# A change to a kernel

A Trainium2 kernel in raw Bass. Each change is traced through the code before it is run; then its result is given, and at the end why.

## The inputs

From the reference program:

~~~python
D_MODEL = 1024
BATCH = 1
SEQ = 1024
DEPTH = 2
DEC_BATCH = 1
DEC_SEQ = 64
PAST_LEN = 512
CHUNK = 64
WIDTH_A = 512
WIDTH_B = 512
MIX_WIDTH = WIDTH_A + WIDTH_B
SSM_GROUP_CH = 16
SSM_GROUPS = WIDTH_A // SSM_GROUP_CH
SSM_STATE = 64
POOL_WINDOWS = (2, 4, 8, 16)
POOL_GROUPS = len(POOL_WINDOWS)
POOL_GROUP_CH = WIDTH_B // POOL_GROUPS
POOL_HIST = max(POOL_WINDOWS) - 1
D_FF = 4 * D_MODEL
RMS_EPS = 1e-5
DT_MIN = 1e-3
DT_MAX = 1e-1
kernel_name = "s5_pool_hybrid_stream_step"
_drawn_inputs = setup_inputs
def setup_inputs(seed: int = 0) -> dict:
    key = jax.random.key(seed)
    ks = jax.random.split(key, 24)
    f32 = jnp.float32
    nrm = lambda k, s, sc: jax.random.normal(k, s, f32) * sc
    n_idx = jnp.arange(SSM_STATE, dtype=f32)
    lam_re = -0.5 + 0.01 * jax.random.normal(ks[5], (DEPTH, SSM_GROUPS, SSM_STATE), f32)
    lam_im = math.pi * n_idx[None, None, :] + 0.01 * jax.random.normal(ks[6], (DEPTH, SSM_GROUPS, SSM_STATE), f32)
    log_dt = jax.random.uniform(ks[7], (DEPTH, SSM_GROUPS), f32, math.log(DT_MIN), math.log(DT_MAX))
    return {
        "x_prompt": nrm(ks[0], (BATCH, SEQ, D_MODEL), 1.0),
        "x_sample": nrm(ks[1], (DEC_BATCH, DEC_SEQ, D_MODEL), 1.0),
        "state_ssm_re": nrm(ks[2], (DEPTH, DEC_BATCH, SSM_GROUPS, SSM_STATE), 0.1),
        "state_ssm_im": nrm(ks[3], (DEPTH, DEC_BATCH, SSM_GROUPS, SSM_STATE), 0.1),
        "state_pool": nrm(ks[4], (DEPTH, DEC_BATCH, POOL_HIST, WIDTH_B), 1.0),
        "g_mix": 1.0 + nrm(ks[8], (DEPTH, D_MODEL), 0.02),
        "g_ffn": 1.0 + nrm(ks[9], (DEPTH, D_MODEL), 0.02),
        "w_in": nrm(ks[10], (DEPTH, D_MODEL, MIX_WIDTH), D_MODEL ** -0.5),
        "ssm_lambda_re": lam_re,
        "ssm_lambda_im": lam_im,
        "ssm_log_dt": log_dt,
        "ssm_b_re": nrm(ks[11], (DEPTH, SSM_GROUPS, SSM_STATE, SSM_GROUP_CH), (2 * SSM_GROUP_CH) ** -0.5),
        "ssm_b_im": nrm(ks[12], (DEPTH, SSM_GROUPS, SSM_STATE, SSM_GROUP_CH), (2 * SSM_GROUP_CH) ** -0.5),
        "ssm_c_re": nrm(ks[13], (DEPTH, SSM_GROUPS, SSM_GROUP_CH, SSM_STATE), (2 * SSM_STATE) ** -0.5),
        "ssm_c_im": nrm(ks[14], (DEPTH, SSM_GROUPS, SSM_GROUP_CH, SSM_STATE), (2 * SSM_STATE) ** -0.5),
        "ssm_d": nrm(ks[15], (DEPTH, WIDTH_A), 1.0),
        "w_glu": nrm(ks[16], (DEPTH, WIDTH_A, WIDTH_A), WIDTH_A ** -0.5),
        "w_pool": nrm(ks[17], (DEPTH, POOL_GROUPS, POOL_GROUP_CH, POOL_GROUP_CH), POOL_GROUP_CH ** -0.5),
        "pool_scale": 1.0 + nrm(ks[18], (DEPTH, WIDTH_B), 0.05),
        "w_out": nrm(ks[19], (DEPTH, MIX_WIDTH, D_MODEL), MIX_WIDTH ** -0.5),
        "w_ff1": nrm(ks[20], (DEPTH, D_MODEL, D_FF), D_MODEL ** -0.5),
        "w_ff2": nrm(ks[21], (DEPTH, D_FF, D_MODEL), D_FF ** -0.5),
        "g_final": 1.0 + nrm(ks[22], (D_MODEL,), 0.02),
    }
def setup_inputs(seed=0):
    import zlib
    import numpy as np
    out = dict(_drawn_inputs(seed))
    spreads = {}
    factors = {'ssm_lambda_re': 3.14, 'ssm_c_re': 3.127, 'ssm_c_im': 3.169, 'g_final': 2.815}
    for name, (base, spread) in spreads.items():
        noise = np.random.default_rng([zlib.crc32(name.encode()), seed]).standard_normal(out[name].shape)
        drawn = base * np.exp(spread * noise) if base else spread * noise
        out[name] = __import__('jax').numpy.asarray(drawn.astype(out[name].dtype))
    for name, factor in factors.items():
        out[name] = (out[name] * factor).astype(out[name].dtype)
    return out
~~~

## The kernel

This version passes the check below. Parts that the changes do not touch are left out, as marked.

~~~python
from contextlib import ExitStack
import numpy as np
import concourse.bass as bass
from concourse import mybir
F32 = mybir.dt.float32
F32R = mybir.dt.float32r
ALU = mybir.AluOpType
ACT = mybir.ActivationFunctionType
P = 128
DM = 1024
LAYERS = 2
SEQ, DSEQ = 1024, 64
BLK = 8
JP, JS = SEQ // BLK, DSEQ // BLK
J = JP + JS
JW = J + 1
T = BLK * J
KD = DM // P
KA = 4
DFF = 4 * DM
GROUPS, CH, ST = 32, 16, 64
GP = GROUPS // 2
EPS = 1e-5
CHUNKS = ((0, 3), (3, 6), (6, 8))
WIDE = 3 * J
B_WIN, B_WOB, B_GLU, B_WOA, B_FF = 0, 8, 12, 14, 18
# ... lines 27 to 31 left out
NM = 17
C_LRE, C_LIM, C_LDT = 0, 16, 32
C_M = 48
C_BRE = C_M + NM * GP
# ... lines 36 to 48 left out
def small_numbers():
    order = []
    def sums(phase):
        order.extend(("sum", phase, c) for c in range(3))
    def turns(l, q):
        order.extend(("turn", l, q, ri) for ri in range(2))
    def kernels(l, q):
# ... lines 56 to 61 stand in the diff
        if t < 6:
            turns(0, t - 2)
        if t in KERNEL_AFTER:
            kernels(0, KERNEL_AFTER[t])
    sums(1)
# ... lines 67 to 75 left out
def hybrid_trunk(nc, x_in, w_blocks, w_pool, prep_in, gain0, layer_in, dstate_in,
# ... lines 77 to 84 left out
    SM = small_numbers()
    with ExitStack() as ctx:
        base = ((nc.sbuf_base + 31) // 32) * 32
        words = (nc.sbuf_usable_end - base) // 4
        def at(name, offset, shape, dt=F32):
            assert offset + int(np.prod(shape[1:])) <= words, name
            return nc.alloc_sbuf_tensor_at(name, list(shape), dt, offset=base + 4 * offset)
        def sem(name):
            return ctx.enter_context(nc.semaphore(name))
# ... lines 94 to 103 left out
        H = KD * T
# ... lines 105 to 108 left out
        cy = at("carry_weights", 2 * H, [P, GP, 2, P])
        kin = at("intra_weights", 2 * H + 4096, [P, GROUPS, P])
        G = 3 * H
        ghi = at("hidden_high", G, [P, KA, T], F32R)
        glo = at("hidden_low", G + 4352, [P, KA, T], F32R)
        ublk = at("u_blocks", G, [P, GROUPS, J])
# ... lines 115 to 125 left out
        class Prep:
            def __init__(self, l):
# ... lines 128 to 132 left out
                self.pp = here("prep_in", [P, C_HIST])
                self.pwr = here("power_re", [P, NM, GP])
                self.pwi = here("power_im", [P, NM, GP])
                self.bbr = here("bbar_re", [P, GP, CH])
                self.bbi = here("bbar_im", [P, GP, CH])
                self.nci = here("minus_c_im", [P, GP, CH])
                self.phase = here("phasor", [P, 2, GP])
                self.diag = here("d_diagonal", [CH, 8, CH][:1] + [8 * CH])
                if l == 0:
                    z = E
                    self.rot_tmp = at("rot_products_0", o, [P, 2, 512])
                    self.yq = at("y_quarter_0", o, [P, 2, 4, BLK + 1, CH])
                    self.xq, self.bt = xq0, stage0
                    self.pt = at("prep_products_0", 4480, [P, 2, 576])
                    self.kst = at("k_stage_0", A + 2176, [CH, 2, 4, P])
                    self.rot = rot
                    assert o + 1152 <= E + 8448
                else:
                    z = o
                    self.rot = at("rotations_1", o, [P, 2, 2, GP // 2, J])
                    self.rot_tmp = at("rot_products_1", o + 4352, [P, 2, 512])
# ... lines 154 to 167 left out
        A = R + 6144
        rms = at("rms", A, [P, T])
        late = at("dve_products_late", A, [P, 4, 4 * J])
        tr = at("work_r", A + 1088, [P, T])
        ts = at("work_s", A + 2176, [P, T])
        S = A + 3264
        ones = at("ones", S, [P, P])
# ... lines 175 to 177 left out
        eps_col = at("epsilon", S + 176, [P, 1])
        dd = at("d_and_init", S + 184, [P, ND])
        prep_of = [Prep(l) for l in range(LAYERS)]
        ps = [ctx.enter_context(nc.psum_tensor(f"tile{i}", [P, 3, 512], F32)) for i in range(2)]
        sm = [ctx.enter_context(nc.psum_tensor(f"small{i}", [P, 512], F32)) for i in range(2)]
# ... lines 183 to 187 left out
        small_done = sem("small_done")
        small_free = sem("small_free")
        carry_done = sem("carry_done")
        carry_free = sem("carry_free")
# ... lines 192 to 199 stand in the diff
        x_kept = sem("x_kept_s")
        rstd = sem("rstd")
        ones_set = sem("ones_set")
        dve = sem("dve_step")
        pp_in = sem("pp_in")
# ... lines 205 to 213 left out
        y_quart = sem("y_quart")
# ... lines 215 to 220 left out
        cy_out = sem("cy_out")
# ... lines 222 to 234 left out
        st_v = sem("st_v")
# ... lines 236 to 265 left out
            return l * NT + T_FF + 12 * cc + m
        def ff2_tile(l, cc, m):
# ... lines 268 to 274 stand in the diff
            def fetch(b):
                l, n = divmod(b, NB)
                if b > 1:
                    sp.wait_ge(wlo_made, b - 1)
                cc, n = divmod(n - B_FF, 8)
                if cc < 0 or n < KA:
                    src = w_blocks[b if cc < 0 else l * NB + B_FF + 16 * (cc // 2) + KA * (cc % 2) + n]
                    sp.dma_start(raw[:, b % 2, :], src).then_inc(raw_landed[b % 2], 16)
# ... lines 283 to 288 left out
            def store_u(l, q):
                sp.wait_ge(tile_free, l * NT + q + 1 + 2)
                sp.dma_start(ua_dram[q * P:(q + 1) * P].rearrange("a t j -> a (t j)"),
                             (tr, ts)[q % 2][:, :]).then_inc(ua_out, 16)
            def turn_u(l, q):
                sp.wait_ge(ua_out, 16 * (KA * l + q + 1))
                for tau in range(BLK):
                    sp.dma_start(ublk[CH * tau:CH * tau + CH, 8 * q:8 * q + 8, :],
                                 ua_dram[q * P:(q + 1) * P, tau, :].rearrange("(g c) j -> c g j", c=CH)
# ... lines 298 to 308 stand in the diff
                for b in range(2, B_FF + 2):
                    if 4 <= b < 8:
                        store_u(l, b - 4)
                    fetch(LB + b)
                    if b == 3:
                        sp.wait_ge(h_made, l * 16 + 8)
                        sp.dma_start(lp[:, :], layer_in[l]).then_inc(lp_in, 16)
                        sp.dma_start(ph[:, :], prep_in[l, :, C_HIST:NPP]).then_inc(ph_in, 16)
                        if l:
                            sp.wait_ge(x_kept, 16 * KD)
                        sp.dma_start(wp[:, :, :].rearrange("p k d -> p (k d)"), w_pool[l]).then_inc(wp_in, 16)
                    if 4 <= b < 8:
                        turn_u(l, b - 4)
                    if b == B_GLU + 1:
                        for q in range(4):
                            sp.wait_ge(ya_out[q], 16 * BLK * (l + 1))
                            sp.dma_start(ya[:, q, :], ya_dram[q * P:(q + 1) * P].rearrange("a t j -> a (t j)")
                                         ).then_inc(ya_in[q], 16)
                for b in range(B_FF + 2, NB + 2):
                    if LB + b < LAYERS * NB:
                        fetch(LB + b)
                    if l == 0 and b == B_FF + 2:
# ... lines 331 to 337 stand in the diff
                        sp.wait_ge(k_out, 256)
                        sp.dma_start(rot[:, :, :, :, :].rearrange("p h i g j -> p (h i g j)"), rot_dram).then_inc(rot_in, 16)
                        sp.dma_start(bt_all[:, :, :, :], bt_dram).then_inc(bt_in, 16)
        @block.tensor
        def _(pe):
            def products(tile, slot, col, k, xh, xl, first, last):
                for n, (wt, xt) in enumerate(((whi, xh), (whi, xl), (wlo, xh))):
                    lhs = wt[:, slot, col * P:(col + 1) * P]
                    for c, (a, b) in enumerate(CHUNKS):
                        mm = pe.matmul(ps[tile][:, c, 0:(b - a) * J], lhs, xt[:, k, a * J:b * J],
                                       start=(first and n == 0), stop=(last and n == 2))
                return mm
            def product(tile, slot, col0, n_k, xh, xl, ready=None, backwards=False):
                order = list(range(n_k))[::-1] if backwards else list(range(n_k))
                for k in order:
                    if ready:
                        ready(k)
                    mm = products(tile, slot, col0 + k, k, xh, xl, k == order[0], k == order[-1])
                mm.then_inc(tile_done, 1)
# ... lines 357 to 360 left out
            def small_at(n):
                pe.wait_ge(small_free, n + 1)
                return sm[n % 2]
# ... lines 364 to 378 stand in the diff
                for ri in range(2):
                    out = small_at(SM["turn", l, q, ri])
                    for g in range(4):
                        mm = pe.transpose(out[:, g * P:(g + 1) * P],
                                          d.xq[:, ri, g, :, :].rearrange("p t c -> p (t c)"),
                                          d.pp[:, C_ID:C_ID + P])
                    mm.then_inc(small_done, 1)
# ... lines 386 to 400 stand in the diff
                    pe.wait_ge(small_free, SM["turn", 0, q, 1] + 1 + 2)
                elif q == 0:
                    pe.wait_ge(bt_in, 16)
                for g in range(4):
# ... lines 405 to 412 stand in the diff
                    mm.then_inc(small_done, 1)
            pe.wait_ge(ones_set, 1)
            for l in range(LAYERS):
                LB, LT = l * NB, l * NT
                for t in range(KD):
                    tile_at(LT + t)
                    block_at(LB + t)
# ... lines 420 to 435 stand in the diff
                            drives(0, t - 3)
                        if 2 <= t < 6:
# ... lines 438 to 440 left out
                    elif 2 <= t < 6:
                        drives(1, t - 2)
                pe.wait_ge(wp_in, 16 * (l + 1))
                for i in range(KA):
# ... lines 445 to 447 left out
                    for c, (a, b) in enumerate(CHUNKS):
                        out = ps[i % 2][:, c, 0:(b - a) * J].rearrange("p (t j) -> p t j", j=J)
                        pe.matmul(out[:, :, 0:JP], wp[:, k, :], ub[:, k, a:b, 2:2 + JP], start=True, stop=True)
                        mm = pe.matmul(out[:, :, JP:J], wp[:, k, :], ub[:, k, a:b, JP + 4:J + 4],
                                       start=True, stop=True)
                    mm.then_inc(tile_done, 1)
# ... lines 454 to 458 left out
                def wob(n):
                    half_tile(B_WOB, T_WOB, n, ybh, ybl, None if n else
                              lambda k: pe.wait_ge(tile_free, LT + T_POOL + KA - k + 2), True)
                def carry(q):
                    if q == 0:
                        pe.wait_ge(small_free, SM["drive", l, GP - 1] + 1 + 2)
                        if l == 0:
                            pe.wait_ge(small_free, SM["kernel", 0, 3, 1] + 1 + 2)
# ... lines 467 to 499 stand in the diff
                    carry(2)
                    wob(4)
                    carry(3)
                    for n in range(5, 8):
                        wob(n)
# ... lines 505 to 508 left out
                pe.wait_ge(carry_free, l * GP + GP)
# ... lines 510 to 546 left out
        def _(act):
            act.sem_inc(small_free, 2)
# ... lines 549 to 555 left out
            def finish(m, phase, gain, keep):
                if m > 2:
                    act.wait_ge(sq_added, 7 * (phase - 1) + m - 2)
                dst = (tr, ts)[m % 2] if m else rms
                act.activation(dst[:, :], x[:, m, :], ACT.Square).then_inc(sq_made, 1)
                if gain is not None:
                    act.activation(hhi[:, m, :], x[:, m, :], ACT.Copy, scale=gain[:, m:m + 1]).then_inc(hhi_made, 1)
# ... lines 563 to 574 stand in the diff
                    act.activation(rms[:, a * J:b * J], sm[n % 2][:, 0:(b - a) * J], ACT.Sqrt,
                                   scale=1.0 / DM, bias=eps_col[:, :]).then_inc(small_free, 1)
            def turns(l, q):
                d = prep_of[l]
                if l == 0 and q:
                    act.wait_ge(small_done, SM["drive", 0, 4 * q - 1] + 1)
# ... lines 581 to 585 left out
                for ri in range(2):
                    n = SM["turn", l, q, ri]
                    act.wait_ge(small_done, n + 1)
                    act.activation(d.bt[:, :, ri, :], sm[n % 2][:, :].rearrange("p (g n) -> p g n", n=P),
                                   ACT.Copy).then_inc(small_free, 1)
            def kernels(l, q):
# ... lines 592 to 596 left out
                for gl in range(2):
                    n = SM["kernel", l, q, gl]
                    act.wait_ge(small_done, n + 1)
                    act.activation(d.kst[:, gl, :, :], sm[n % 2][0:CH, :].rearrange("p (g n) -> p g n", n=P),
                                   ACT.Copy).then_inc(small_free, 1)
            def drives(l, q):
                for g in range(4 * q, 4 * q + 4):
                    n = SM["drive", l, g]
                    act.wait_ge(small_done, n + 1)
                    act.activation(w[:, g, :, 0:J], sm[n % 2][:, 0:2 * J].rearrange("p (r j) -> p r j", j=J),
                                   ACT.Copy).then_inc(small_free, 1)
            def exponents(l):
                d = prep_of[l]
                act.wait_ge(pp_in, 16 * (l + 1))
                act.activation(d.q[:, 0, :], d.pp[:, C_LDT:C_LDT + GP], ACT.Exp).then_inc(prep_a, 1)
            def sines(l):
# ... lines 613 to 616 left out
                act.activation(d.k[:, :, :], d.r[:, :, :], ACT.Sin, scale=0.5).then_inc(prep_a, 1)
# ... lines 618 to 622 left out
            for m in range(KD):
                act.wait_ge(x_in_s[m], 16)
                act.activation(hhi[:, m, :], x[:, m, :], ACT.Copy, scale=g0[:, m:m + 1]).then_inc(hhi_made, 1)
# ... lines 626 to 633 stand in the diff
                LB, LT = l * NB, l * NT
                for t in range(KD):
# ... lines 636 to 657 left out
                def wob_ahead(i):
                    ahead(LB + B_WOB + i + 2, LT + T_WOB + 2 * i + 1)
                def carried(q):
                    for u in range(4 * q, 4 * q + 4):
                        act.wait_ge(carry_done, l * GP + u + 1)
                        g = 2 * (u - u % 2) + u % 2
                        act.activation(ublk[:, g:g + 3:2, :], sm[u % 2][:, 0:2 * J].rearrange("p (n j) -> p n j", j=J),
                                       ACT.Copy).then_inc(carry_free, 1)
                    act.wait_ge(carry_free, l * GP + 4 * q + 4)
                    for tau in range(BLK):
                        act.dma_start(ya_dram[q * P:(q + 1) * P, tau, :].rearrange("(g c) j -> c g j", c=CH),
                                      ublk[CH * tau:CH * tau + CH, 8 * q:8 * q + 8, :]).then_inc(ya_out[q], 16)
# ... lines 670 to 697 stand in the diff
                    for pt_, out in halves(ps[m % 2], (tr, ts)[m % 2][:, :]):
                        ins = act.activation(out, pt_, ACT.Sigmoid)
# ... lines 700 to 710 left out
                for cc in range(NC):
                    for m in range(KA):
                        n = ff1_tile(l, cc, m)
                        act.wait_ge(tile_free, n + 1 + 2)
                        act.activation(ghi[:, m, :], tr[:, :], ACT.Square).then_inc(ghi_made, 1)
# ... lines 716 to 743 left out
        def _(v):
# ... lines 745 to 755 left out
                                    ALU.subtract).then_inc(wlo_made, 1)
            def low_h(m, n, gain):
# ... lines 758 to 769 stand in the diff
                return ap.unsqueeze(1).broadcast_to([P, n, GP])
            def angles(l):
                d = prep_of[l]
                lre, lim = d.pp[:, C_LRE:C_LRE + GP], d.pp[:, C_LIM:C_LIM + GP]
                ms = d.pp[:, C_M:C_M + NM * GP].rearrange("p (m g) -> p m g", g=GP)
# ... lines 775 to 793 left out
            def discretised(l):
# ... lines 795 to 827 left out
                t0, t1 = (a[:, :, :].rearrange("p m g -> p (m g)")[:, 0:256].rearrange("p (g c) -> p g c", c=CH)
                          for a in (d.th, d.k))
                tt(d.bbr[:, :, :], qr, br, ALU.mult)
                tt(t0, qi, bi, ALU.mult)
                tt(d.bbi[:, :, :], qr, bi, ALU.mult)
                tt(t1, qi, br, ALU.mult)
                step.wait()
                tt(d.bbr[:, :, :], d.bbr[:, :, :], t0, ALU.subtract)
                tt(d.bbi[:, :, :], d.bbi[:, :, :], t1, ALU.add)
                v.tensor_scalar(d.nci[:, :, :], d.pp[:, C_CIM:C_CIM + 256].rearrange("p (g c) -> p g c", c=CH),
                                -1.0, None, ALU.mult).then_inc(tables_made, 1)
                step.wait()
                v.wait_ge(tables_made, l + 1)
            def doubled(l, n, h):
                d = prep_of[l]
                r = d.rot[:, h]
                nh = 2 if h == slice(0, 2) else 1
                r = d.rot if nh == 2 else d.rot[:, h:h + 1]
                t0, t1 = (d.rot_tmp[:, i, 0:nh * 8 * n].rearrange("p (h g j) -> p h g j", h=nh, j=n) for i in range(2))
                fr, fi = (r[:, :, i, :, n - 1:n].broadcast_to([P, nh, 8, n]) for i in range(2))
                sr, si = (r[:, :, i, :, 0:n] for i in range(2))
                for ri, (a, b, op) in enumerate(((sr, si, ALU.subtract), (si, sr, ALU.add))):
                    step.wait()
                    tt(t0, a, fr, ALU.mult)
                    tt(t1, b, fi, ALU.mult)
                    step.wait()
                    tt(r[:, :, ri, :, n:2 * n], t0, t1, op)
            def rotations(l, piece):
                d = prep_of[l]
                if piece == 0:
                    step.wait()
                    for i in range(2):
                        step(v.tensor_copy(d.rot[:, :, i, :, 0:1],
                                           d.phase[:, i, :].rearrange("p (h g) -> p h g", h=2).unsqueeze(3)))
                    for n in (1, 2, 4, 8):
                        for h in range(2):
                            doubled(l, n, h)
                elif piece == 1:
                    for n in (16, 32):
                        for h in range(2):
                            doubled(l, n, h)
                else:
                    h = piece - 2
                    doubled(l, 64, h)
                    step.wait()
                    for i in range(2):
                        ins = v.tensor_copy(d.rot[:, h, i, :, JP:J], d.rot[:, h, i, :, 0:JS])
                        if i:
                            ins.then_inc(rot_made, 1)
                        else:
                            step(ins)
            def drive_weights(l, q):
                d = prep_of[l]
                if q:
                    v.wait_ge(small_done, SM["turn", l, q - 1, 1] + 1)
                if l and q == 0:
                    v.wait_ge(rot_out, 16)
                pr, pi = (t[:, 0:BLK, 4 * q:4 * q + 4].rearrange("p m g -> p g m").unsqueeze(3)
                          .broadcast_to([P, 4, BLK, CH]) for t in (d.pwr, d.pwi))
                br, bi = (t[:, 4 * q:4 * q + 4, :].unsqueeze(2).broadcast_to([P, 4, BLK, CH]) for t in (d.bbr, d.bbi))
                t0, t1 = (d.pt[:, i, 0:512].rearrange("p (g m c) -> p g m c", m=BLK, c=CH) for i in range(2))
                step.wait()
                tt(t0, pr, br, ALU.mult)
                tt(t1, pi, bi, ALU.mult)
                step.wait()
                tt(d.xq[:, 0, :, :, :], t0, t1, ALU.subtract)
                step.wait()
                tt(t0, pr, bi, ALU.mult)
                tt(t1, pi, br, ALU.mult)
                step.wait()
                v.tensor_tensor(d.xq[:, 1, :, :, :], t0, t1, ALU.add).then_inc(x_quart, 1)
                v.wait_ge(x_quart, l * 4 + q + 1)
            def carry_weights(l, q):
                d = prep_of[l]
                if q:
                    v.wait_ge(small_done, SM["kernel", l, q - 1, 1] + 1)
                    v.wait_ge(cy_out, 32 * (l * 4 + q))
                cr = d.pp[:, C_CRE:C_CRE + 256].rearrange("p (g c) -> p g c", c=CH)
                ci = d.pp[:, C_CIM:C_CIM + 256].rearrange("p (g c) -> p g c", c=CH)
                pr, pi = (t[:, BLK:2 * BLK + 1, 4 * q:4 * q + 4].rearrange("p m g -> p g m").unsqueeze(3)
                          .broadcast_to([P, 4, BLK + 1, CH]) for t in (d.pwr, d.pwi))
                t0, t1 = (d.pt[:, i, :].rearrange("p (g m c) -> p g m c", m=BLK + 1, c=CH) for i in range(2))
                ab = [[t[:, 4 * q:4 * q + 4, :].unsqueeze(2).broadcast_to([P, 4, BLK + 1, CH]) for t in pair]
                      for pair in ((cr, ci), (d.nci, cr))]
                step.wait()
                tt(t0, pr, ab[0][0], ALU.mult)
                tt(t1, pi, ab[0][1], ALU.mult)
                step.wait()
                tt(d.yq[:, 0, :, :, :], t0, t1, ALU.subtract)
                step.wait()
                tt(t0, pr, ab[1][0], ALU.mult)
                tt(t1, pi, ab[1][1], ALU.mult)
                step.wait()
                v.tensor_tensor(d.yq[:, 1, :, :, :], t0, t1, ALU.subtract).then_inc(y_quart, 1)
                v.wait_ge(y_quart, l * 4 + q + 1)
            def fix_kernel(l, q):
# ... lines 924 to 932 left out
                v.wait_ge(small_free, SM["kernel", l, q, 1] + 1 + 2)
# ... lines 934 to 973 left out
            def pre(l, q, tmp=scratch):
                v.wait_ge(small_free, SM["drive", l, 4 * q + 3] + 1 + 2)
                if l and q == 0:
                    v.wait_ge(rot_in, 16)
                if l == 0 and q % 2 == 0:
                    v.wait_ge(rot_made, q // 2 + 1)
                turned(q, -1, 0, tmp)
            def scan(l, q):
                if q == 0:
                    v.wait_ge(dd_in, 16 * (l + 1))
                step.wait()
                for g in range(4 * q, 4 * q + 4):
                    for ri in range(2):
                        step(v.tensor_tensor_scan(w[:, g, ri, 0:JP], rmag[:, g:g + 1].to_broadcast([P, JP]),
                                                  w[:, g, ri, 0:JP], 0.0, ALU.mult, ALU.add))
                        step(v.tensor_tensor_scan(w[:, g, ri, JP:J], rmag[:, g:g + 1].to_broadcast([P, JS]),
                                                  w[:, g, ri, JP:J], dd[:, D_INIT + ri * GP + g:D_INIT + ri * GP + g + 1],
                                                  ALU.mult, ALU.add))
            def post(l, q, tmp=late):
                turned(q, 1, 1, tmp)
                step.wait()
                g = slice(4 * q, 4 * q + 4)
                for s, j in enumerate((JP, J)):
                    step(v.tensor_copy(fin[:, s, :, g], w[:, g, :, j].rearrange("p g r -> p r g")))
                step.wait()
                step(v.memset(w[:, g, :, 0:1], 0.0))
                v.tensor_copy(w[:, g, :, JP],
                              dd[:, D_INIT:D_INIT + 2 * GP].rearrange("p (r g) -> p g r", r=2)[:, g, :]).then_inc(st_v, 1)
                v.wait_ge(st_v, l * 4 + q + 1)
                step.wait()
            v.memset(eps_col[:, :], EPS)
            v.memset(ones[:, :], 1.0).then_inc(ones_set, 1)
            v.memset(zero[:, :], 0.0).then_inc(zero_set, 1)
            angles(0)
            split_lo(0)
            v.wait_ge(const_in, 16)
# ... lines 1010 to 1020 stand in the diff
                    v.wait_ge(tile_done, LT + t + 1)
                    if t >= 2:
                        v.wait_ge(ua_out, 16 * (KA * l + t - 1))
                    for pt_, out, r in halves(ps[t % 2], (tr, ts)[t % 2][:, :], (rms[:, :],)):
# ... lines 1025 to 1027 left out
                def win_b(t):
                    k = KD - 1 - t
                    v.wait_ge(tile_done, LT + t + 1)
                    if l == 0 and t == KD - 1:
                        v.wait_ge(small_done, SM["turn", 0, 3, 1] + 1)
# ... lines 1033 to 1057 left out
                def add_to_x(n, m):
                    v.wait_ge(tile_done, n + 1)
                    for pt_, xt in halves(ps[n % 2], x[:, m, :]):
                        ins = v.tensor_tensor(xt, pt_, xt, ALU.add)
                    ins.then_inc(tile_free, 1)
                def wob(m):
                    v.wait_ge(x_back[m], 16 * (l + 1))
                    add_to_x(LT + T_WOB + m, m)
                    if m % 2 and m < 7:
                        split_lo(LB + B_WOB + m // 2 + 2)
# ... lines 1068 to 1076 stand in the diff
                    carry_weights(0, 0)
                    win_a(3)
                    drive_weights(0, 2)
# ... lines 1080 to 1087 stand in the diff
                    fix_kernel(0, 1)
                    pooled(0, 3)
                    win_b(6)
                    carry_weights(0, 3)
# ... lines 1092 to 1095 left out
                    fix_kernel(0, 3)
                    pooled(0, 0)
# ... lines 1098 to 1118 stand in the diff
                    win_a(0)
                    win_a(1)
                    win_a(2)
                    pre(1, 0)
                    scan(1, 0)
                    post(1, 0, scratch)
# ... lines 1125 to 1153 left out
                for m in range(KA):
                    v.wait_ge(sig_made, l * KA + m + 1)
                    v.tensor_tensor(ya[:, m, :], ya[:, m, :], (tr, ts)[m % 2][:, :], ALU.mult).then_inc(tile_free, 1)
# ... lines 1157 to 1166 left out
                for cc in range(NC):
                    for m in range(KA):
# ... lines 1169 to 1174 left out
                        v.tensor_tensor(ts[:, :], tr[:, :], tr[:, :], ALU.mult).then_inc(sq_v, 1)
                        split_lo(ff_block(l, cc, m) + 2)
                        h = (l * NC + cc) * KA + m + 1
                        v.wait_ge(sq_v, h)
# ... lines 1179 to 1195 stand in the diff
                        if m % 2:
                            split_lo(ff_block(l, cc, KA + m // 2) + 2)
                        if l == 0 and m == 6 and cc in PREP_CHUNKS:
                            fix_kernel(1, PREP_CHUNKS[cc])
# ... lines 1200 to 1206 left out
        def _(pool):
            def add_squares(phase):
                for m in range(1, KD):
                    pool.wait_ge(sq_made, 8 * phase + m + 1)
                    if m > 1:
                        pool.wait_ge(sq_added, 7 * (phase - 1) + m - 1)
                    pool.tensor_tensor(rms[:, :], rms[:, :], (tr, ts)[m % 2][:, :], ALU.add).then_inc(sq_added, 1)
# ... lines 1214 to 1217 left out
            def drive_weights_out(q):
                pool.wait_ge(small_free, SM["turn", 1, q, 1] + 1 + 2)
                pool.dma_start(bt_dram[:, 4 * q:4 * q + 4, :, :], prep_of[1].bt[:, :, :, :]).then_inc(bt_out, 16)
# ... lines 1221 to 1226 left out
            def kernels_out(l, q):
                pool.wait_ge(k_fixed, l * 4 + q + 1)
                for gl in range(2):
                    pool.dma_start(k_dram[l, :, 8 * q + gl:8 * q + 8:2, 112:240],
                                   prep_of[l].kst[:, gl, :, :]).then_inc(k_out, 16)
# ... lines 1232 to 1234 left out
            def carry_in(l):
                pool.wait_ge(tile_done, l * NT + KD)
                pool.wait_ge(cy_out, 128 * (l + 1))
                pool.dma_start(cy[:, :, :, :], cy_dram[l]).then_inc(cy_in, 16)
# ... lines 1239 to 1289 left out
def kernel(**inputs):
# ... lines 1291 to 1340 left out
    outs = {"y_t": (KD, P, T), "pool_t": (LAYERS, P, 128), "ssm_t": (LAYERS, P, 64)}
# ... lines 1342 to 1352 left out
~~~

## The check

Each version is built for the chip and then run in the instruction-level simulator with its race detector on. The run must end, and the outputs must be finite and agree with the reference within bounds. A version can fail by a data race, a semaphore race, a deadlock, NaN or inf, wrong values, a read of memory that it has not written, or a refusal by the build. The simulator fills memory that was never written with NaN and refuses most reads of bytes that still belong to an earlier tile.

## Change 1, to the kernel above

~~~diff
--- before.py
+++ after.py
@@ -56,6 +56,7 @@
         order.extend(("kernel", l, q, gl) for gl in range(2))
     def drives(l, q):
         order.extend(("drive", l, 4 * q + g) for g in range(4))
+    sums(0)
     for t in range(2, 8):
         if 3 <= t < 7:
             drives(0, t - 3)
@@ -192,8 +193,7 @@
         const_in = sem("const_in")
         x_in_s = [sem(f"x_in{i}") for i in range(KD)]
         sq_made = sem("sq_made")
-        sq_summed = sem("sq_summed")
-        roots_made = sem("roots_made")
+        first_added = sem("first_added")
         sq_added = sem("sq_added")
         hhi_made = sem("hhi_made")
         h_made = sem("h_made")
@@ -268,7 +268,7 @@
             return l * NT + T_FF + 12 * cc + KA + m
         def ff_block(l, cc, n):
             return l * NB + B_FF + 8 * cc + n
-        PREP_CHUNKS = {cc: cc - 1 for cc in range(1, 5)}
+        PREP_CHUNKS = {cc: cc - 2 for cc in range(2, 6)}
         block = ctx.enter_context(nc.Block())
         @block.sync
         def _(sp):
@@ -298,11 +298,14 @@
                                  ).then_inc(ublk_in[q], 16)
             def load_prep(l):
                 sp.dma_start(prep_of[l].pp[:, 0:C_BRE], prep_in[l, :, 0:C_BRE]).then_inc(pp_in, 16)
+                load_more(l)
+            def load_more(l):
                 sp.dma_start(prep_of[l].pp[:, C_BRE:], prep_in[l, :, C_BRE:C_HIST]).then_inc(bc_in, 16)
                 sp.dma_start(dd[:, :], dstate_in[l]).then_inc(dd_in, 16)
             sp.dma_start(g0[:, :], gain0).then_inc(const_in, 16)
-            load_prep(0)
+            sp.dma_start(prep_of[0].pp[:, 0:C_BRE], prep_in[0, :, 0:C_BRE]).then_inc(pp_in, 16)
             fetch(0)
+            load_more(0)
             fetch(1)
             for l in range(LAYERS):
                 LB, LT = l * NB, l * NT
@@ -331,7 +334,7 @@
                         sp.wait_ge(zlo_made, KA)
                         sp.wait_ge(st_v, 4)
                         load_prep(1)
-                    if l == 0 and b == B_FF + 8 * 6:
+                    if l == 0 and b == B_FF + 8 * 6 + 3:
                         sp.wait_ge(rot_out, 16)
                         sp.wait_ge(bt_out, 64)
                         sp.wait_ge(cy_out, 256)
@@ -364,15 +367,12 @@
             def sum_part(phase, c):
                 a, b = CHUNKS[c]
                 out = small_at(SM["sum", phase, c])
-                pe.wait_ge(sq_added, 7 * phase)
+                if phase:
+                    pe.wait_ge(sq_added, 7 * phase)
+                else:
+                    pe.wait_ge(first_added, KD - 1)
                 pe.matmul(out[:, 0:(b - a) * J], ones[:, :], rms[:, a * J:b * J],
                           start=True, stop=True).then_inc(small_done, 1)
-            def summed(m):
-                pe.wait_ge(sq_made, m + 1)
-                for c, (a, b) in enumerate(CHUNKS):
-                    mm = pe.matmul(ps[1][:, c, 0:(b - a) * J], ones[:, :], (rms, tr, ts)[m % 3][:, a * J:b * J],
-                                   start=(m == 0), stop=(m == KD - 1))
-                mm.then_inc(sq_summed, 1)
             def turns(l, q):
                 d = prep_of[l]
                 pe.wait_ge(x_quart, l * 4 + q + 1)
@@ -386,15 +386,16 @@
             def kernels(l, q):
                 d = prep_of[l]
                 pe.wait_ge(y_quart, l * 4 + q + 1)
-                for gl in range(2):
-                    out = small_at(SM["kernel", l, q, gl])
-                    rows = slice(ST * gl, ST * gl + ST)
-                    for g in range(4):
-                        for ri, b in enumerate((d.bbr, d.bbi)):
-                            mm = pe.matmul(out[0:CH, g * P:(g + 1) * P], b[rows, 4 * q + g, :],
+                outs = [small_at(SM["kernel", l, q, gl]) for gl in range(2)]
+                for g in range(4):
+                    for ri, b in enumerate((d.bbr, d.bbi)):
+                        for gl in range(2):
+                            rows = slice(ST * gl, ST * gl + ST)
+                            mm = pe.matmul(outs[gl][0:CH, g * P:(g + 1) * P], b[rows, 4 * q + g, :],
                                            d.yq[rows, ri, g, 0:BLK, :].rearrange("p t c -> p (t c)"),
                                            start=(ri == 0), stop=(ri == 1))
-                    mm.then_inc(small_done, 1)
+                            if g == 3 and ri == 1:
+                                mm.then_inc(small_done, 1)
             def drives(l, q):
                 pe.wait_ge(ublk_in[q], 16 * BLK * (l + 1))
                 if l == 0:
@@ -405,8 +406,8 @@
                     n = SM["drive", l, 4 * q + g]
                     out = small_at(n)
                     bt = stage0[:, g] if l == 0 else bt_all[:, 4 * q + g]
-                    for gl in range(2):
-                        for ri in range(2):
+                    for ri in range(2):
+                        for gl in range(2):
                             mm = pe.matmul(out[ST * gl:ST * gl + ST, ri * J:(ri + 1) * J],
                                            bt[:, ri, ST * gl:ST * gl + ST],
                                            ublk[:, 2 * (4 * q + g) + gl, :], start=True, stop=True)
@@ -420,16 +421,11 @@
                     def ready(k):
                         if t == 0:
                             pe.wait_ge(h_made, l * 16 + k + 1)
-                        if l and t == 1 and k == 1:
-                            sum_part(2, 0)
-                            sum_part(2, 1)
-                        if l and t == 1 and k == 4:
-                            sum_part(2, 2)
-                        if l == 0 and t == 0 and k:
-                            summed(k - 1)
-                    if l == 0 and t == 1:
-                        summed(KD - 1)
-                        pe.wait_ge(roots_made, 3)
+                        if t == 1 and k == 1:
+                            sum_part(2 * l, 0)
+                            sum_part(2 * l, 1)
+                        if t == 1 and k == 4:
+                            sum_part(2 * l, 2)
                     product(t % 2, t % 2, 0, KD, hhi, hlo, ready)
                     if l == 0:
                         if 3 <= t < 7:
@@ -467,33 +463,38 @@
                         pe.wait_ge(kin_in, 16 * BLK * (l + 1))
                         pe.wait_ge(cy_in, 16 * (l + 1))
                     pe.wait_ge(st_v, l * 4 + q + 1)
-                    for u in range(4 * q, 4 * q + 4):
-                        if u >= 2:
-                            pe.wait_ge(carry_free, l * GP + u - 1)
-                        gl = u % 2
-                        rows = slice(ST * gl, ST * gl + ST)
+                    for u in range(4 * q, 4 * q + 4, 2):
+                        for gl in range(2):
+                            if u:
+                                pe.wait_ge(carry_free, l * GP + u + gl - 1)
+                            for i in range(2):
+                                pe.matmul(sm[gl][:, i * J:(i + 1) * J], kin[:, 2 * (u + i) + gl, :],
+                                          ublk[:, 2 * (u + i) + gl, :], start=(i == 0), stop=False)
                         for i in range(2):
-                            g = u - gl + i
-                            out = sm[gl][:, i * J:(i + 1) * J]
-                            pe.matmul(out, kin[:, 2 * g + gl, :], ublk[:, 2 * g + gl, :], start=True, stop=False)
-                            pe.matmul(out, cy[rows, g, 0, :], w[rows, g, 0, 0:J], start=False, stop=False)
-                            mm = pe.matmul(out, cy[rows, g, 1, :], w[rows, g, 1, 0:J], start=False, stop=True)
-                        mm.then_inc(carry_done, 1)
+                            for ri in range(2):
+                                for gl in range(2):
+                                    rows = slice(ST * gl, ST * gl + ST)
+                                    mm = pe.matmul(sm[gl][:, i * J:(i + 1) * J], cy[rows, u + i, ri, :],
+                                                   w[rows, u + i, ri, 0:J], start=False, stop=(i == 1 and ri == 1))
+                                    if i == 1 and ri == 1:
+                                        mm.then_inc(carry_done, 1)
                 if l == 0:
-                    for n in range(4):
-                        wob(n)
+                    wob(0)
+                    wob(1)
+                    wob(2)
                     carry(0)
+                    wob(3)
+                    wob(4)
                     carry(1)
-                    wob(4)
+                    wob(5)
                     carry(2)
-                    wob(5)
                     carry(3)
                     wob(6)
                     wob(7)
                 else:
                     wob(0)
+                    wob(1)
                     carry(0)
-                    wob(1)
                     carry(1)
                     wob(2)
                     wob(3)
@@ -563,12 +564,6 @@
                 if keep is not None:
                     act.dma_start(keep, x[:, m, :]).then_inc(x_kept, 16)
             def roots(phase):
-                if phase == 0:
-                    act.wait_ge(sq_summed, KD)
-                    for c, (a, b) in enumerate(CHUNKS):
-                        act.activation(rms[:, a * J:b * J], ps[1][:, c, 0:(b - a) * J], ACT.Sqrt,
-                                       scale=1.0 / DM, bias=eps_col[:, :]).then_inc(roots_made, 1)
-                    return
                 for c, (a, b) in enumerate(CHUNKS):
                     n = SM["sum", phase, c]
                     act.wait_ge(small_done, n + 1)
@@ -626,8 +621,8 @@
                 if m == 0:
                     sines(0)
                 if m > 2:
-                    act.wait_ge(sq_summed, m - 2)
-                act.activation((rms, tr, ts)[m % 3][:, :], x[:, m, :], ACT.Square).then_inc(sq_made, 1)
+                    act.wait_ge(first_added, m - 2)
+                act.activation(((tr, ts)[m % 2] if m else rms)[:, :], x[:, m, :], ACT.Square).then_inc(sq_made, 1)
             split_hi(1)
             act.wait_ge(ones_set, 1)
             for l in range(LAYERS):
@@ -670,28 +665,35 @@
                 def gelus(q):
                     act.wait_ge(ya_in[q], 16 * (l + 1))
                     act.activation(ya[:, q, :], ya[:, q, :], ACT.Gelu_apprx_tanh).then_inc(gelu_made, 1)
+                def z(q):
                     act.wait_ge(gelu_made, l * KA + q + 1)
-                    if q == 0:
-                        act.wait_ge(st_v, l * 4 + 4)
                     act.activation(zhi[:, q, :], ya[:, q, :], ACT.Copy).then_inc(z_made, 1)
                 if l == 0:
                     wob_ahead(0)
+                    carried(0)
                     wob_ahead(1)
-                    carried(0)
                     carried(1)
-                    carried(2)
-                    wob_ahead(2)
-                    carried(3)
-                else:
-                    carried(0)
-                    wob_ahead(0)
-                    carried(1)
-                    wob_ahead(1)
+                    gelus(0)
                     carried(2)
                     carried(3)
                     wob_ahead(2)
-                for q in range(4):
-                    gelus(q)
+                else:
+                    wob_ahead(0)
+                    carried(0)
+                    carried(1)
+                    wob_ahead(1)
+                    gelus(0)
+                    carried(2)
+                    carried(3)
+                    wob_ahead(2)
+                act.wait_ge(st_v, l * 4 + 4)
+                gelus(1)
+                z(0)
+                gelus(2)
+                z(1)
+                gelus(3)
+                z(2)
+                z(3)
                 wob_ahead(3)
                 for m in range(KA):
                     act.wait_ge(tile_done, LT + T_GLU + m + 1)
@@ -758,12 +760,14 @@
                 v.wait_ge(hhi_made, n + 1)
                 v.scalar_tensor_tensor(hlo[:, m, :], x[:, m, :], gain[:, m:m + 1], f32(hhi[:, m, :]),
                                        ALU.mult, ALU.subtract).then_inc(h_made, 1)
+            def add_first(m):
+                v.wait_ge(sq_made, m + 1)
+                if m > 1:
+                    v.wait_ge(first_added, m - 1)
+                v.tensor_tensor(rms[:, :], rms[:, :], (tr, ts)[m % 2][:, :], ALU.add).then_inc(first_added, 1)
             def inverse(phase):
                 for c, (a, b) in enumerate(CHUNKS):
-                    if phase:
-                        v.wait_ge(small_free, SM["sum", phase, c] + 1 + 2)
-                    else:
-                        v.wait_ge(roots_made, c + 1)
+                    v.wait_ge(small_free, SM["sum", phase, c] + 1 + 2)
                     v.reciprocal(rms[:, a * J:b * J], rms[:, a * J:b * J]).then_inc(rstd, 1)
                 v.wait_ge(rstd, 3 * phase + 3)
             def over(ap, n):
@@ -1010,11 +1014,11 @@
             for m in range(KD):
                 v.wait_ge(x_in_s[m], 16)
                 low_h(m, m, g0)
-                if m == 3:
-                    discretised(0)
+                if m > 1:
+                    add_first(m - 1)
+            add_first(KD - 1)
             split_lo(1)
-            rotations(0, 0)
-            rotations(0, 1)
+            discretised(0)
             for l in range(LAYERS):
                 LB, LT = l * NB, l * NT
                 def win_a(t):
@@ -1068,9 +1072,9 @@
                 if l == 0:
                     inverse(0)
                     win_a(0)
-                    rotations(0, 2)
+                    rotations(0, 0)
                     win_a(1)
-                    rotations(0, 3)
+                    rotations(0, 1)
                     drive_weights(0, 0)
                     win_a(2)
                     drive_weights(0, 1)
@@ -1080,8 +1084,7 @@
                     carry_weights(0, 1)
                     fix_kernel(0, 0)
                     win_b(4)
-                    pre(0, 0)
-                    scan(0, 0)
+                    rotations(0, 2)
                     drive_weights(0, 3)
                     win_b(5)
                     carry_weights(0, 2)
@@ -1098,21 +1101,26 @@
                     v.wait_ge(lp_in, 16)
                     for i in range(KA):
                         y_b(i)
+                    pre(0, 0, late)
+                    scan(0, 0)
+                    wob(0)
+                    post(0, 0)
+                    wob(1)
                     pre(0, 1, late)
                     scan(0, 1)
-                    post(0, 0)
+                    wob(2)
                     post(0, 1)
-                    wob(0)
+                    rotations(0, 3)
+                    wob(3)
                     pre(0, 2, late)
+                    wob(4)
                     scan(0, 2)
-                    wob(1)
                     post(0, 2)
-                    wob(2)
+                    wob(5)
                     pre(0, 3, late)
                     scan(0, 3)
-                    wob(3)
                     post(0, 3)
-                    for m in range(4, KD):
+                    for m in range(6, KD):
                         wob(m)
                 else:
                     inverse(2)
@@ -1179,17 +1187,15 @@
                         v.wait_ge(ghi_made, h)
                         v.tensor_tensor(glo[:, m, :], ts[:, :], f32(ghi[:, m, :]), ALU.subtract).then_inc(hid_made, 1)
                         if l == 0:
-                            if cc == 0:
-                                (angles, discretised, lambda l: rotations(l, 0), lambda l: rotations(l, 1))[m](1)
+                            if cc == 0 and m < 3:
+                                (angles, discretised, lambda l: rotations(l, 0))[m](1)
+                            elif cc == 1 and m < 3:
+                                rotations(1, 1 + m)
                             elif cc in PREP_CHUNKS:
-                                q = PREP_CHUNKS[cc]
-                                if m == 0 and q == 0:
-                                    rotations(1, 2)
-                                    rotations(1, 3)
                                 if m == 1:
-                                    drive_weights(1, q)
-                                if m == 3:
-                                    carry_weights(1, q)
+                                    drive_weights(1, PREP_CHUNKS[cc])
+                                if m == 2:
+                                    carry_weights(1, PREP_CHUNKS[cc])
                     for m in range(KD):
                         n = ff2_tile(l, cc, m)
                         add_to_x(n, m)
~~~

### Trace

1. The hunks in order.
- `small_numbers`: `sums(0)` is added first, so later small numbers rise by 3.
- Semaphores: `sq_summed` and `roots_made` go; `first_added` comes.
- `PREP_CHUNKS` becomes cc 2..5.
- SP: `load_prep(0)` is split around `fetch(0)`; the reload of `rot` and `bt_all` moves 3 blocks later.
- PE `sum_part`: phase 0 uses `sm`; `summed` (bank group `ps[1]`) is removed.
- PE `kernels`: gl is interleaved over two `sm` banks. `drives`: ri and gl are swapped.
- PE `ready`: sums at t == 1 for both layers.
- PE `carry`: pairs of u, new start flags, new `wob`/`carry` order.
- ACT: `roots(0)` takes the common path, phase-0 squares go to `rms`/`tr`/`ts`, and the gelu/z order changes.
- DVE: `add_first`, `inverse`, and new places for `discretised(0)`, `rotations(0, *)`, `pre`/`scan`/`post(0, *)`, `wob`, and the layer-1 preparation.

2. Phase-0 sum. Who writes `rms`, `tr` and `ts`, and can ACT overwrite one too early? ACT writes m=0 to `rms`, 1 to `ts`, 2 to `tr`, 3 to `ts`. At m=3 it waits `first_added` >= 1, which is `add_first(1)` having read `ts`. At m=7 it waits 5, and `add_first(5)` read `ts`. DVE `add_first(1)` waits `sq_made` >= 2, covering `rms` and `ts`; `add_first(m)` waits `first_added` >= m-1. PE waits `KD - 1` = 7, which seven adds reach. Closed.

3. Small numbers. sums(0) are 0, 1, 2. PE issues them at t=1 (k=1 twice, k=4), before any turn at t=2. `small_free` starts at 2, so number 0 waits 1, number 1 waits 2, and number 2 waits 3, meaning ACT has freed number 0. ACT `roots` increments `small_free` after each Sqrt, and `inverse` waits n+3. The order agrees with the list.

4. `kernels` now claims two banks at once. Can that deadlock? Numbers n and n+1 need `small_free` n+1 and n+2, so ACT must have freed all numbers through n-1, and those were issued earlier. Row tiles 0-63 and 64-127 now run next to each other, and the skill page "PSUM — Partial Sum Buffer" warns about different row tiles in one bank. `outs[0]` and `outs[1]` have consecutive numbers, hence different `sm` tensors. Each bank sees ri=0 start, ri=1 accumulate, then the next g. The clear for g+1 touches only finished columns. Both increments come in gl order. Closed.

5. `drives`: all products have `start=True, stop=True` and none accumulates, so the swap changes no sum.

6. `carry`: u=0, gl=0: kin i=0 has start=True and clears the bank's bits; kin i=1 has start=False and finds columns J..2J clear, so it overwrites. The cy products then add to both halves, and gl=1 does this in `sm[1]`. `carry_done` rises gl=0 then gl=1. For u=2, gl=0 the wait is `carry_free` >= 1, and gl=1 waits 2; each is the release of that bank. In the old code the pair at u=0 used g = 0, 1 and u=1 used g = 0, 1; the new `u + i` gives the same. Closed.

7. Layer-0 order of `wob` and `carry`. PE issues wob 0, 1, 2; wob(2) needs DVE wob(0), which precedes `post(0, 0)`. carry(0) needs `st_v` 1 from `post(0, 0)`. PE wob(3) needs DVE wob(1); wob(4) needs DVE wob(2), which stands before `post(0, 1)`. DVE wob(4) needs PE wob(4), issued before carry(1). No cycle appears there.

8. `rotations(0, *)` moved. Which memory does it write? `doubled` writes `d.rot_tmp` halves `t0, t1`. For l == 0:
`self.rot_tmp = at("rot_products_0", o, [P, 2, 512])`
`self.yq = at("y_quarter_0", o, [P, 2, 4, BLK + 1, CH])`
These are adjacent lines with the same `o`, so words o..o+1024 of the scratch lie inside `yq`'s o..o+1152. Before the change every `rotations(0, *)` stood ahead of `carry_weights(0, 0)`, so `yq` was not yet live.

9. Now DVE runs `carry_weights(0, 1)`, `fix_kernel(0, 0)`, `win_b(4)`, `rotations(0, 2)`, `drive_weights(0, 3)`, `win_b(5)`, `carry_weights(0, 2)`. `carry_weights(0, 1)` fills `yq` and raises `y_quart` to 2. Readers are then PE `kernels(0, 1)` (`d.yq[rows, ri, g, 0:BLK, :]`) and the outgoing copy counted by `cy_out`. Is `yq` released before `rotations(0, 2)`? The release waits are in the next `carry_weights`: `v.wait_ge(small_done, SM["kernel", l, q - 1, 1] + 1)` and `v.wait_ge(cy_out, 32 * (l * 4 + q))`, that is `cy_out` >= 64 for q=2. Both come after the rotation.

10. Does an earlier DVE wait cover it? `fix_kernel(0, 0)` waits for kernel (0, 0) only. `win_b(4)` waits `tile_done` >= 5, product 4. PE issues `kernels` after the product of its step; the table `KERNEL_AFTER` is left out, as are parts of `win_b`. Even if kernels(0, 1) preceded product 4, the outgoing copy's completion is tied to neither. Inside `rotations(0, 2)` piece 2 calls `doubled(l, 64, h)`, whose only wait is `step.wait()`, DVE's own. With n=64, `t0` and `t1` take all 512 words each, covering nearly the whole of `yq`. Nothing printed orders that write against the readers.

11. `rotations(0, 3)` repeats the write after `carry_weights(0, 3)`: `fix_kernel(0, 3)` covers the PE reader, and no printed DVE wait names `cy_out` >= 128 before it. It stands after `post(0, 1)` and three `wob` steps, whose `x_back` waits may cover the copies through left-out lines.

12. Other moved users. `pre(0, 0, late)` writes A..A+2176, over `rms` and `tr`; it now sits where `pre(0, 1, late)` already began, after the windows. `pre(0, 2)` needs `rot_made` >= 2, and `rotations(0, 3)` precedes it. Layer-1 rotations finish in cc 0 and 1, ahead of `carry_weights(1, 0)` in cc 2. These close.

13. Weighing: sums, small numbers, flags and the wob order hold. The scratch of `rotations(0, 2)` overwrites `yq` of quarter 1 while PE and a DMA may still read it, with both release waits placed later. The race detector should report an unordered write and read in SBUF before any output is compared; corrupted carry or kernel weights would be the value-side form of the same fault.

Verdict before the run: it fails with a data race (chance of passing: 5 in 100).

### Result

The version failed with a data race.

~~~text
RaceCondition: Single-core race (core 0)
WRITE(rot_products_0_99) without proper synchronization with prior op READ(y_quarter_0_100) that updates cy_out to 48, but this WRITE only waited on cy_out >= 32. The prior op is SDMA packets on SWDGE queue 0 (qPoolDynamic) engines 0,1,2,3,4,5,6,7,8,9,10,11,12,13,14,15 (#6 on engine 0).
Prior Instruction I-17716 :  PL DMACopy wait:S[y_quart]>=2 out=[dt.float32@cy_dram_set+1024:[[4096, 128], [256, 4], [1, 128]]] in=[dt.float32@y_quarter_0_100_set+16:[[1152, 128], [144, 4], [1, 128]]] queue=qPoolDynamic mode=Copy oob_is_err=True cce_op=AluOpType.bypass single_packet=False ant_dge_precooked=False  update:S[cy_out]+=16
Current Instruction I-15255 : DVE TensorTensor wait:S[dve_step]>=137 out=[dt.float32@rot_products_0_99_set:[[1024, 128], [1, 512]]] in=[dt.float32@rotations_72_set:[[4352, 128], [136, 8], [1, 64]], dt.float32@rotations_72_set+63:[[4352, 128], [136, 8], [0, 64]]] op=AluOpType.mult  update:S[dve_step]++1
~~~

## Trying a fix

Steps 8 to 10 found it: I-15255 writes `rot_products_0` while I-17716, the quarter 1 copy taking `cy_out` to 48, reads `y_quarter_0`; DVE had waited only for 32. Step 11 leaves `rotations(0, 3)` open. Both writes need the release waits of `carry_weights`.

~~~diff
--- before.py
+++ after.py
@@ -907,4 +907,6 @@
                     v.wait_ge(small_done, SM["kernel", l, q - 1, 1] + 1)
                     v.wait_ge(cy_out, 32 * (l * 4 + q))
+                    if l == 0 and q > 1:
+                        rotations(0, q)
                 cr = d.pp[:, C_CRE:C_CRE + 256].rearrange("p (g c) -> p g c", c=CH)
                 ci = d.pp[:, C_CIM:C_CIM + 256].rearrange("p (g c) -> p g c", c=CH)
@@ -1085,5 +1087,4 @@
                     fix_kernel(0, 0)
                     win_b(4)
-                    rotations(0, 2)
                     drive_weights(0, 3)
                     win_b(5)
@@ -1111,5 +1112,4 @@
                     wob(2)
                     post(0, 1)
-                    rotations(0, 3)
                     wob(3)
                     pre(0, 2, late)
~~~

Pieces 2 and 3 now follow the kernel and `cy_out` waits, for 64 and 96, and precede the next fill of `yq`. No wait is added or moved ahead of `drive_weights(0, 3)`. `rot_made` still reaches 1 and 2 before `pre(0, 0)` and `pre(0, 2)`. The risk is a second fault hidden by the first, in left-out aliases or in the reordered PE and ACT work. Chance of passing: 77 in 100.

The patched version deadlocked.

~~~text
DeadlockException: Deadlock detected!
simulate(): machine quiescent with 10 timeline(s) still parked — deadlock:
  Core 0: DVE waits for ACT, ACT waits for PE, PE waits for DVE.
  Core 0: DVE is stuck at I-15610 (TensorTensor, kernel.py:757): whi_made (Sem102) is 12 and must be >= 13. ACT I-13937 (Activation, kernel.py:552) would add 1, but comes 13 instructions after I-13919, where ACT is stuck; 151 more instructions would add to it.
  Core 0: ACT is stuck at I-13919 (Activation, kernel.py:659): carry_done (Sem108) is 12 and must be >= 13. PE I-1771 (Matmult, kernel.py:477) would add 1, but comes 11 instructions after I-1759, where PE is stuck; 19 more instructions would add to it.
[cut]
~~~

### A second try, on top of the first

The first fault is gone; a second one, which the race hid, now shows. DVE waits for `whi_made` 13 in a low split, the one of block 12 in `wob(5)`. ACT makes that high half in `wob_ahead(2)`, which change 1 placed behind `carried(3)`. ACT waits there for `carry_done` 13, the first of `carry(3)`. PE stands 11 instructions before that increment. Ten products of `carry(3)` precede it, so PE is likely at the wait for `st_v` 4. `post(0, 3)` gives it, behind `wob(5)` on DVE. The message is cut before naming PE's wait. A repair that keeps the new PE and DVE order must free block 12 before `carried(3)`. Putting `wob_ahead(2)` back between `carried(2)` and `carried(3)` does so and keeps the new PE and DVE order.

~~~diff
--- before.py
+++ after.py
@@ -676,6 +676,6 @@
                     gelus(0)
                     carried(2)
+                    wob_ahead(2)
                     carried(3)
-                    wob_ahead(2)
                 else:
                     wob_ahead(0)
~~~

`wob_ahead(2)` waits for tile `T_WOB + 5`, which PE issues as `wob(5)` before `carry(2)`, so it is ready once `carried(2)` ends. DVE then passes `wob(5)` and reaches `post(0, 3)`, and PE gets `st_v` 4. Layer 1 keeps its order, because there `wob(5)` follows `carry(3)` on PE. Still untested are the early `gelus(0)` of layer 1, the later stages and the layer-1 preparation, where an alias in left-out lines could race. Chance of passing: 77 in 100.

The patched version passed the check.

The run confirms both repairs in the simulator, not on a chip. They cure the race and the deadlock and add no wait. Pieces 2 and 3 give up the places that change 1 gave them: piece 3 now runs among the windows, before `post(0, 1)`. The first try says that both writes need the release waits of `carry_weights`. Where change 1 put it, `rotations(0, 3)` already stood behind those waits, which end at `cy_out` 96; the quarter 3 copies, `cy_out` 128, were covered there by the `x_back[0]` wait of `wob(0)`, on a load that Pool issues after its own wait for 128. Its earlier place needs only 96. `wob_ahead(2)` regains its earlier place. That `wob_ahead(2)` waits for tile `T_WOB + 5` is a guess, since the body of `ahead` is left out.

## Why change 1 failed

Two buffers at one offset need the release of the last reader before the other is written. Where that reader is a DMA, the page "DMA: Bandwidth & Descriptors" of the Trainium skill gives what counts as its release: only the full semaphore count shows that the transfer has finished. Before the change, all `rotations(0, *)` ran before `yq` was first filled.

The deadlock's rule: a wait may not stand in front of the engine's own step that the awaited event needs. Before the change, DVE ran `post(0, 3)` ahead of `wob(5)`, and ACT ran `wob_ahead(2)` ahead of `carried(3)`.

On a chip nothing orders the two either, so wrong carry weights could reach `cy_dram`; not run.

The trace in hindsight. The verdict before the run was right. Steps 8 to 10 decided it: the shared `o`, the release waits placed after the rotation, and a rotation that waits only on DVE's own step. The message confirms the DMA reader. It does not name the PE reader of step 10, which stays open because `KERNEL_AFTER` and parts of `win_b` are left out.

Step 11's `rotations(0, 3)` over `yq` was not reported by any run. The patched version places it behind the waits in `carry_weights(0, 3)`.

The trace missed the second fault, and step 7's "No cycle appears there" is false. That step followed PE and DVE but left out ACT, whose `wob_ahead(2)` the change had put behind `carried(3)`. The run of the first try showed the cycle. Step 13 repeats the error where it says that the wob order holds. The passing run raised no objection to the sums, pairing and flags of steps 2 to 6, which the patched version keeps.

To carry over. When a step that uses scratch is moved later in an engine's order, list every buffer placed at the same offset, and check that the waits for their last readers, DMA completions included, come before the new position. When several engines are reordered, follow each wait through all of them before calling the order free of cycles.
